# A change to a kernel

A Trainium2 kernel in raw Bass. Each change is traced through the code before it is run; then its result is given, and at the end why.

## The inputs

From the reference program:

~~~python
D_MODEL = 1024
BATCH = 1
SEQ = 512
DEPTH = 1
HEAD_DIM = 64
N_HEADS = 8
N_KV_HEADS = 2
GROUP = N_HEADS // N_KV_HEADS
WINDOW = 128
BLOCK = 128
ATTN_SCALE = HEAD_DIM ** -0.5
ATTN_WIDTH = N_HEADS * HEAD_DIM
KV_WIDTH = N_KV_HEADS * HEAD_DIM
CONV_GROUPS = 8
CONV_WIDTH = CONV_GROUPS * 64
CONV_K = 3
IN_WIDTH = ATTN_WIDTH + 2 * KV_WIDTH + 3 * CONV_WIDTH + 2 * D_MODEL
D_FF = 2816
FFN_CONV_K = 3
NORM_EPS = 1e-5
DEPTH_2 = 2
CHUNK = 64
MIX_WIDTH = D_MODEL
ATT_HEADS = 8
ATT_HEAD_DIM = 64
ATT_WIDTH = ATT_HEADS * ATT_HEAD_DIM
LEFT_CHUNKS = 8
BAND = (LEFT_CHUNKS + 1) * CHUNK
REL_CLIP = 256
RET_HEADS = 4
RET_HEAD_DIM = 128
RET_WIDTH = RET_HEADS * RET_HEAD_DIM
SPLIT_WIDTHS = (ATT_WIDTH, ATT_WIDTH, ATT_WIDTH, ATT_WIDTH,
                RET_WIDTH, RET_WIDTH, RET_WIDTH, RET_WIDTH)
IN_WIDTH_2 = sum(SPLIT_WIDTHS)
EPS = 1e-6
ROPE_BASE = 10000.0
NEG_INF = -1e30
_drawn_inputs = setup_inputs
def setup_inputs(seed=0):
    out = dict(first_inputs(seed))
    for name, value in second_inputs(seed + 1).items():
        if name != "x":
            out[name + "_2"] = value
    return out
def setup_inputs(seed=0):
    import zlib
    import numpy as np
    out = dict(_drawn_inputs(seed))
    spreads = {}
    factors = {'sinks': 7.599, 'ffn_norm': 2.922, 'rel_bias_2': 8.0, 'final_gain_2': 2.867}
    for name, (base, spread) in spreads.items():
        noise = np.random.default_rng([zlib.crc32(name.encode()), seed]).standard_normal(out[name].shape)
        drawn = base * np.exp(spread * noise) if base else spread * noise
        out[name] = __import__('jax').numpy.asarray(drawn.astype(out[name].dtype))
    for name, factor in factors.items():
        out[name] = (out[name] * factor).astype(out[name].dtype)
    return out
~~~

## The kernel

This version passes the check below. Parts that the changes do not touch are left out, as marked.

~~~python
from contextlib import ExitStack
import numpy as np
import concourse.bass as bass
from concourse import mybir
F32 = mybir.dt.float32
F32R = mybir.dt.float32r
I32 = mybir.dt.int32
ALU = mybir.AluOpType
ACT = mybir.ActivationFunctionType
P = 128
SEQ = 512
NB = SEQ // P
D = 1024
KT = D // P
# ... lines 15 to 25 left out
LAYERS = 2
# ... lines 27 to 37 left out
ATT2_SLOTS = [92 + 16 * (r // 2) + 12 * (r % 2) for r in range(len(ROUNDS2) + 3)]
# ... lines 39 to 77 left out
def two_pi_parts(scale):
    rest, parts = 2 * np.pi * scale, []
    for _ in range(5):
        unit = 2.0 ** (np.floor(np.log2(rest)) - 8)
# ... lines 82 to 89 left out
):
# ... lines 91 to 101 left out
    ident = keep("ident", [P, P], F32)
# ... lines 103 to 119 left out
    squares = keep("squares", [P, 2, SEQ], F32)
# ... lines 121 to 133 left out
    r_tok = keep("r_tok", [P, 2, NB], F32)
# ... lines 135 to 137 left out
    def at(name, shape, dt, kb):
        size = int(np.prod(shape[1:])) * 4
        end = region + int(kb * K) + size
        assert end <= 229344, (name, end - 229344)
        return nc.alloc_sbuf_tensor_at(name, shape, dt, offset=region + int(kb * K))
# ... lines 143 to 164 left out
    blocks_turned = at("blocks_turned", [P, 4, SEQ], F32, 80)
# ... lines 166 to 172 left out
    val_y = squares
# ... lines 174 to 192 left out
    angle = at("angle", [P, SEQ], F32, 88)
    gained = at("gained", [P, 2, SEQ], F32, 88)
    turns_i = nc.alloc_sbuf_tensor_at("turns_i", [P, SEQ], I32, offset=squares_at)
# ... lines 196 to 201 stand in the diff
    def soft1(r, half):
        return soft1_pair[r % 2][:, half, :]
    def soft2(r, half):
# ... lines 205 to 211 left out
    def mixed_columns(n, step):
        return slice((2 * (n % 2) + step) * P, (2 * (n % 2) + step + 1) * P)
# ... lines 214 to 223 left out
    def round_banks(n):
        return (aux[2], main[3]) if n % 2 else (aux[0], aux[1])
    def spans(steps, blocks):
        at, placed = 0, []
        for t, b in steps:
            width = P * len(blocks(b))
            placed.append((t, b, blocks(b), slice(at, at + width)))
# ... lines 231 to 243 left out
    def states(head):
        return squares[:, head % 2, 0:STATES * P]
    def sem(name):
        return nc.alloc_semaphore(name)
# ... lines 248 to 294 left out
    probs_ready = sem("probs_ready")
# ... lines 296 to 298 left out
    probs_turned = sem("probs_turned")
# ... lines 300 to 335 left out
    y_ready = sem("y_ready")
    angle_ready = sem("angle_ready")
    rotary_ready = sem("rotary_ready")
# ... lines 339 to 345 stand in the diff
    left_ready = sem("left_ready")
    right_added = sem("right_added")
    right_squared = sem("right_squared")
    right_ready = sem("right_ready")
# ... lines 350 to 354 left out
    class Steps:
# ... lines 356 to 363 left out
        def enter_pass(self, passes_before, per_pass):
            self.first = self.n
            self.counts = {self.n + j: self.engine.snap(passes_before * per_pass + (self.n + j))
                           for j in range(1, per_pass + 1)}
        def leave_loop(self, passes):
            self.n, self.counts = self.first + passes * (self.n - self.first), {}
# ... lines 370 to 372 left out
        return taps[:].rearrange("p (j g i c) -> p j g i c", j=3, g=2, c=2)[:, j, :, bass.ds(i, 1), :]\
            .rearrange("p j g i c -> p j g (i c)")
# ... lines 375 to 383 stand in the diff
        return u >= ROWS or u >= IN2 and (u - IN2) % LAYER_UNITS < VALUE_UNITS
    def raw_unit(u):
# ... lines 386 to 394 left out
    def _(sp):
        moves = [((ATT1_SLOTS[r] + 16) / 8, r, turned1(r // 2)) for r in range(0, len(ROUNDS1), 2)]
        for layer in range(LAYERS):
            moves += [(IN2 + LAYER_UNITS * layer + (ATT2_SLOTS[r] + 16) / 8,
                       len(ROUNDS1) + len(ROUNDS2) * layer + r, turned2(r // 2)) for r in range(0, len(ROUNDS2), 2)]
        def move_blocks(n, turned):
            sp.wait_ge(probs_turned, 2 * n + 4)
            if n >= 4:
                sp.wait_ge(mixed, n - 2)
            for a in range(4):
                for b in range(4):
# ... lines 406 to 412 stand in the diff
        def panel(n, first, second):
            moves_before(n)
            if n >= 2:
                sp.wait_ge(lo_ready, 2 * n - 2)
            load(n % 2, first, second)
        def load(slot, first, second):
            sp.dma_start(raw[:, slot, 0:4, :], first).then_inc(raw_loaded[slot], 16)
            sp.dma_start(raw[:, slot, 4:8, :], second).then_inc(raw_loaded[slot], 16)
        def projection(n, w, c0):
            panel(n, tile_rows(w, 0, 4, c0, 256), tile_rows(w, 4, 4, c0, 256))
        def x_chunk(c):
            sp.dma_start(x_rows[:, :, 256 * c:256 * c + 256],
                         x[0, :, 256 * c:256 * c + 256].rearrange("(b p) d -> p b d", p=P))\
                .then_inc(x_loaded[c], 16)
        def small_loads():
            rows = lambda v: v.rearrange("(t p) -> t p", p=P)
            sp.dma_start(vec_rows[C_BIN:C_FFN, :], rows(b_in[0])).then_inc(vec_loaded, 16)
            sp.dma_start(vec_rows[C_FFN:C_FIN, :], rows(ffn_norm[0])).then_inc(vec_loaded, 16)
            sp.dma_start(vec_rows[C_FIN:C_GAIN, :], rows(final_norm)).then_inc(vec_loaded, 16)
            sp.dma_start(vec_rows[C_GAIN:C_FGAIN, :],
                          norm_gain_2.rearrange("l (t p) -> (l t) p", p=P)).then_inc(vec_loaded, 16)
            sp.dma_start(vec_rows[C_FGAIN:C_CONV, :], rows(final_gain_2)).then_inc(vec_loaded, 16)
            sp.dma_start(vec_rows[C_CONV:N_COLS, :],
                          conv_w[0].rearrange("j (t p) -> (j t) p", p=P)).then_inc(vec_loaded, 16)
            sp.dma_start(tap_rows[:], ffn_conv_w[0].rearrange("j (t c) -> (j t) c", c=P)
                          .rearrange("(a p) c -> p a c", a=2)).then_inc(vec_loaded, 16)
            sp.dma_start(sink_cols[:], sinks.to_broadcast((P, 8))).then_inc(vec_loaded, 16)
            sp.dma_start(bias_rows[:], rel_bias_2.rearrange("l h r -> (l h) r")).then_inc(bias_loaded, 16)
            sp.dma_start(consts[:], constants[:, RET_HEADS * SEQ:])\
                .then_inc(const_loaded, 16)
        FIRST_PIECES = ((0, 2), (2, 2), (4, 4))
        def first_panel(i, piece):
            k, n = FIRST_PIECES[piece]
            rows = tile_rows(w_in[0], k, n, IN1_TILES[2 * i] * P, 256)
            sp.dma_start(raw[:, i, k:k + n, :], rows)\
# ... lines 448 to 459 left out
        for i in range(2, 17):
            projection(i, w_in[0], IN1_TILES[2 * i] * P)
            if i == 6:
                sp.wait_ge(band_ready, 1)
                sp.dma_start(band_rows, band[:]).then_inc(band_stored, 16)
# ... lines 465 to 469 left out
        with sp.Fori(0, FF_PASSES) as i:
            counts = snapped(sp, [4 * i + UP - 2, 4 * i + UP])
            columns = snapped(sp, [256 * i, 256 * i + D_FF])
            for part in range(2):
                halves = [w_up[0][512 * j:512 * j + 512, bass.ds(columns[part], 256)]
                          .rearrange("(k p) c -> p k c", p=P) for j in range(2)]
                sp.wait_ge(lo_ready, counts[part])
                load((UP // 2 + part) % 2, *halves)
        for i in range(11):
            pair = []
            for j in (2 * i, 2 * i + 1):
                half, k = j // 11, 2 * (j % 11)
                rows = tile_rows(w_down[0], k, 2, 512 * half, 512)
                pair.append(rows.rearrange("p k (c n) -> p k c n", c=2))
            n = DOWN // 2 + i
            sp.wait_ge(lo_ready, 2 * n - 2)
            for j in range(2):
                dst = raw[:, n % 2, 4 * j:4 * j + 4, :].rearrange("p (k c) n -> p k (c n)", c=2)
                src = pair[j].rearrange("p k c n -> p k (c n)")
                sp.dma_start(dst, src).then_inc(raw_loaded[n % 2], 16)
        def rows_panel(n, w, pair, column):
            moves_before(n)
            sp.wait_ge(lo_ready, 2 * n - 2)
# ... lines 493 to 495 left out
        for layer in range(LAYERS):
# ... lines 497 to 506 left out
        sp.wait_ge(rotated, 8 * LAYERS)
        sp.dma_start(gain_row[:], final_gain_2.rearrange("(a d) -> a d", a=1).to_broadcast((P, D)))\
            .then_inc(gain_loaded, 16)
        for b in range(NB):
            rows = slice(b * P, (b + 1) * P)
            sp.wait_ge(right_ready, b + 1)
            sp.dma_start(out[0, rows, 512:], out_rows[:, b, 512:]).then_inc(out_stored, 16)
            if b < NB - 1:
                sp.wait_ge(left_ready, b + 1)
                sp.dma_start(out[0, rows, 0:512], out_rows[:, b, 0:512]).then_inc(out_stored, 16)
        sp.wait_ge(out_stored, 32 * NB)
    @block.tensor
    def _(pe):
        def products(u, bank, rows, right_hi, right_lo, first, last, waits=None):
# ... lines 521 to 532 left out
        def project(u, phase, between=None, hi=x_hi, lo=x_lo, ready=x_ready, wait=False):
            operands_wait(u)
            bank = all_banks[main_bank(u)][:]
# ... lines 536 to 570 left out
        def mix(n, spans, value, turned):
# ... lines 572 to 575 left out
            for step, (t, b, blocks, columns) in enumerate(spans):
                for j, kb in enumerate(blocks):
                    for half in range(2):
                        rows = slice(64 * half, 64 * half + 64)
# ... lines 580 to 584 left out
        def score(n, spans, queries, keys):
            for t, b, blocks, columns in spans:
                query = queries[:, t, b * P:(b + 1) * P]
                key = keys(t)[:, blocks[0] * P:(blocks[-1] + 1) * P]
                for half in range(2):
                    if n >= 2 and columns.start == 0:
                        pe.wait_ge(peaked, 2 * (n - 2) + half + 1)
                    rows = slice(64 * half, 64 * half + 64)
# ... lines 593 to 608 left out
        pe.transpose(aux[3][:, 0:KT], vec_rows[0:KT, :], ident[0:KT, 0:KT]).then_inc(vec_turned, 1)
# ... lines 610 to 632 left out
        def first_products(u, k):
# ... lines 634 to 638 left out
            done = products(u, main[u][:], [k], [x_hi[:, k, :]], [x_lo[:, k, :]], False, k == KT - 1)
# ... lines 640 to 655 left out
        pe.transpose(aux[0][:, 0:N_COLS], vec_rows[:], ident[0:N_COLS, 0:N_COLS])
        for a in range(2):
            done = pe.transpose(aux[0][:, 128 + 66 * a:194 + 66 * a], tap_rows[:, a, :],
                                ident[0:66, 0:66])
# ... lines 660 to 680 left out
        for u in range(BRANCH, OUT1):
# ... lines 682 to 686 left out
            products(u, main[u % 4][:], range(4), [attn_hi[:, k, :] for k in range(4)],
# ... lines 688 to 699 left out
        with pe.Fori(1, FF_PASSES) as i:
            weights = snapped(pe, [4 * i + UP + part + 1 for part in range(4)])
            banks = snapped(pe, [4 * i + UP + part - 3 for part in range(4)])
            for part in range(4):
# ... lines 704 to 706 left out
                products(u, main[u % 4][:], range(KT), [x_hi[:, k, :] for k in range(KT)],
                         [x_lo[:, k, :] for k in range(KT)], True, True).then_inc(unit_done, 1)
        for u in range(DOWN, IN2):
            panel, c = divmod(u - DOWN, 2)
            pe.wait_ge(lo_ready, u + 1)
            for j in (2 * panel, 2 * panel + 1):
# ... lines 713 to 716 left out
                for ch in range(2):
                    bank = (main if half else aux)[2 * c + ch][:]
                    done = products(u, bank, [4 * (j % 2) + ch, 4 * (j % 2) + 2 + ch],
# ... lines 720 to 736 stand in the diff
                attention_slot(r, len(ROUNDS1) + len(ROUNDS2) * layer, rounds2, q2, lambda t: k2[:, t, :],
                               lambda t, kb, half: v2[:, kb, t * P + 64 * half:t * P + 64 * half + 64],
                               turned2)
            def ret_score(head, n):
# ... lines 741 to 749 left out
                for b in range(STATES):
                    done = pe.transpose(block_of(aux[1], b + 1), block_of(rk[:, head, :], b), ident[:])
# ... lines 752 to 774 left out
            def ret_turn(head, n):
# ... lines 776 to 778 left out
                for b in range(NB):
                    done = pe.transpose(block_of(aux[3], b), block_of(rq[:, head, :], b), ident[:])
# ... lines 781 to 799 left out
            def value_products(u, b, k):
                bank = main[b][:]
                hi, lo = weight_rows(u, k)
                x, rest = [t[:, k, b * P:(b + 1) * P] for t in (x_hi, x_lo)]
                pe.matmul(bank, x, hi, start=k == 0, stop=False)
                pe.matmul(bank, rest, hi, start=False, stop=False)
                return pe.matmul(bank, x, lo, start=False, stop=k == KT - 1)
            for i in range(VALUE_UNITS):
# ... lines 808 to 825 left out
                if i == 1:
                    sum_norm((3 + layer) * KT, 2 - layer)
                if i == 3:
# ... lines 829 to 836 stand in the diff
                    if 8 * i + k in ATT2_SLOTS:
                        slot2(ATT2_SLOTS.index(8 * i + k))
# ... lines 839 to 846 stand in the diff
                    for k in range(KT - 1):
                        if u == u0 + 32:
                            pe.wait_ge(y_ready, KT * layer + k + 1)
                        products(u, main[u % 4][:], [k], [y_hi[:, k, :]], [y_lo[:, k, :]], k == 0, False)
# ... lines 851 to 853 left out
                for u in (u0 + 32, u0 + 33):
                    products(u, main[u % 4][:], [KT - 1], [y_hi[:, KT - 1, :]], [y_lo[:, KT - 1, :]],
# ... lines 856 to 858 left out
        def row_products(v, b, k):
            u, bank = ROWS + v, (main if v < 4 else aux)[b][:]
            hi, lo = weight_rows(u, k)
            y, rest = [t[:, k, b * P:(b + 1) * P] for t in (y_hi, y_lo)]
            pe.matmul(bank, y, hi, start=k == 0, stop=False)
            pe.matmul(bank, rest, hi, start=False, stop=False)
            return pe.matmul(bank, y, lo, start=False, stop=k == KT - 1)
        for v in range(6):
            pe.wait_ge(lo_ready, ROWS + v + 1)
            for k in (2 * (v % 4), 2 * (v % 4) + 1):
                if v < 4:
                    pe.wait_ge(y_ready, KT * (LAYERS - 1) + k + 1)
                for b in range(NB):
                    if k == 0 and v == 0:
                        pe.wait_ge(bank_empty, emptied(ROWS - NB + b))
# ... lines 874 to 883 left out
    def _(act):
# ... lines 885 to 887 left out
        def preload(function):
            act.activation(unused[:], ident[:, 0:1], function)
        act.wait_ge(ident_ready, 1)
        preload(ACT.Copy)
        def split(u, loaded=None, done=None):
# ... lines 893 to 898 left out
            act.activation(w_hi[:, u % 4, :, :], raw_unit(u), ACT.Copy).then_inc(hi_ready, 1)
        def input_tile(n, k, gain):
            act.activation(x_hi[:, k, :], h[:, k, :], ACT.Copy, scale=gain).then_inc(x_hi_ready, 1)
            square(n, k)
        def square(n, k, two=False):
# ... lines 904 to 911 left out
            act.activation(squares[:, n % 2, :], h[:, k, :], ACT.Square)\
                .then_inc(sq_ready, 1)
        def norm_root(index, norms):
            act.wait_ge(norm_inverted, index + 1)
            act.activation(r_tok[:, 0:norms, :], r_tok[:, 0:norms, :], ACT.Sqrt).then_inc(root_ready, 1)
        def spread(index, target):
            act.wait_ge(factor_spread, index + 1)
            act.activation(target, aux[3][:], ACT.Copy).then_inc(factor_ready, 1)
        def exps(n, r, spans, soft, sinks=False):
            for half in range(2):
                act.wait_ge(peak_ready, 2 * n + half + 1)
                for step, (t, b, blocks, columns) in enumerate(spans):
                    which = (slice(None), n % 2, half, slice(step, step + 1))
# ... lines 925 to 942 left out
        def split_piece(u, piece):
            act.wait_ge(raw_loaded[u // 2] if piece == 2 else piece_loaded[u // 2][piece], 16)
            rows = (slice(0, 2), slice(2, 4), slice(4, 8))[piece]
            act.activation(w_hi[:, u, rows, :], raw[:, u // 2, rows, (u % 2) * P:(u % 2 + 1) * P],
                           ACT.Copy).then_inc(hi_ready if piece == 2 else half_hi, 1)
# ... lines 948 to 980 left out
        def attn_round(t):
            act.wait_ge(mixed_read, 2 * t + 2)
            act.activation(attn_hi[:, t, :], q1[:, t, :], ACT.Copy).then_inc(attn_hi_ready, 1)
        for u in range(IN1, BRANCH):
# ... lines 985 to 996 left out
            if u < 6:
                act.wait_ge(bank_empty, u + 1)
                row = q1[:, u, :] if u < 4 else k_raw[:] if u == 4 else v_raw[:]
# ... lines 1000 to 1007 left out
                else:
                    act.activation(row, row, ACT.Identity, bias=bias).then_inc(biased, 1)
            if u == 9:
                act.wait_ge(v_turned, 1)
                turned_v = aux[3][:].rearrange("p (b g d) -> p b g d", b=NB, g=2)
                act.activation(v_rows[:], turned_v, ACT.Copy).then_inc(v_ready, 1)
# ... lines 1014 to 1017 left out
            if u in (11, 12, 17, 18):
                t = (11, 12, 17, 18).index(u)
                act.wait_ge(conv_made, t + 1)
                act.activation(conv_hi[:, t, :], conv_f[:], ACT.Copy).then_inc(conv_hi_ready, 1)
# ... lines 1022 to 1032 left out
        for u in range(BRANCH, OUT1):
# ... lines 1034 to 1039 left out
            act.activation(merged_hi[:, m, :], gates[:, m, :], ACT.Copy).then_inc(merged_hi_ready, 1)
# ... lines 1041 to 1054 left out
        def finish_value(part, k, count):
            act.wait_ge(g_made, count)
            act.activation(g_hi[:, bass.ds(k, 1), :].rearrange("p k s -> p (k s)"), val_y[:, part, :],
                           ACT.Copy).then_inc(g_hi_ready, 1)
# ... lines 1059 to 1096 left out
        for u in range(DOWN, IN2):
# ... lines 1098 to 1105 left out
            if panel in (5, 10):
                n0 = (0 if panel == 5 else 4) + 2 * c
                for n in (n0, n0 + 1):
                    k = DOWN_ORDER[n]
                    act.wait_ge(bank_empty, DOWN + n + 1)
                    act.activation(x_hi[:, k, :], h[:, k, :], ACT.Copy, scale=gg[:, k:k + 1])\
# ... lines 1112 to 1116 left out
        for layer in range(LAYERS):
# ... lines 1118 to 1124 left out
            def ret_slot(r, layer=layer):
                head, phase = divmod(r, 4)
                n = 4 * layer + head
                if phase >= 1 and head < RET_HEADS:
                    act.wait_ge(ret_state_made, STATES * n + phase)
                    act.activation(block_of(states(head), phase - 1), aux[1][:, 0:P], ACT.Copy)\
                        .then_inc(ret_state_ready, 1)
                if phase == 0 and 1 <= head <= RET_HEADS:
                    act.wait_ge(ret_read, n)
                    for b in range(NB):
                        done = act.activation(block_of(decayed[:, (head - 1) % 2, :], b),
                                              block_of(rq[:, head - 1, :], b), ACT.Square,
                                              accum_out=r_tok[:, 0, b:b + 1])
                    done.then_inc(ret_squared, 1)
                if phase == 2 and head >= 1:
                    act.wait_ge(ret_inverted, n)
                    act.activation(r_tok[:, 0, :], r_tok[:, 0, :], ACT.Sqrt).then_inc(ret_root_ready, 1)
                if phase == 0 and head >= 2:
                    act.wait_ge(ret_turned, n - 1)
                    act.activation(rq[:, head - 2, :], aux[3][:], ACT.Copy).then_inc(ret_normed, 1)
            def slot(s, layer=layer):
                for r, steps_before in enumerate(ATT2_SLOTS):
                    if 4 * s < steps_before <= 4 * s + 4:
                        slot2(r)
                for r in range(0, len(ROUNDS2), 2):
                    if 4 * s < ATT2_SLOTS[r] + DIVIDED_AFTER <= 4 * s + 4:
# ... lines 1151 to 1159 left out
            for i in range(32):
                u = u0 + i
                if i == 3:
                    act.wait_ge(root_ready, 3 + layer)
                    for b in range(NB):
# ... lines 1165 to 1168 left out
                        act.activation(v2[:, b, :], main[b][:], ACT.Copy,
                                       scale=r_tok[:, 1 - layer, b:b + 1]).then_inc(bank_empty, 1)
                slot(2 * i)
                if 17 <= i < 25:
                    n = 8 * layer + i - 17
                    act.wait_ge(bank_empty, emptied(u - 1))
                    if n >= 2:
                        act.wait_ge(rotated, n - 1)
                    act.activation(swapped(n)[0:64, :], straight(n)[64:128, :], ACT.Copy)
# ... lines 1178 to 1187 stand in the diff
                if i < 31:
                    split(u + 4)
                if i == 1:
# ... lines 1191 to 1200 left out
                if i >= 25:
                    t = i - 25
                    act.wait_ge(y_made, 8 * layer + t + 1)
                    act.activation(y_hi[:, t, :], gate2[:, (u - 1) % 4, :], ACT.Copy)\
                        .then_inc(y_hi_ready, 1)
            act.wait_ge(y_made, 8 * layer + 8)
            act.activation(y_hi[:, 7, :], gate2[:, (u0 + 31) % 4, :], ACT.Copy).then_inc(y_hi_ready, 1)
            split(u0 + 35)
            if layer < LAYERS - 1:
                for i in range(8):
                    u = u0 + 32 + i
                    act.wait_ge(unit_done, u + 1)
                    split(u + 4)
# ... lines 1214 to 1220 stand in the diff
            act.wait_ge(unit_done, ROWS + v + 1)
            split(ROWS + v + 4)
        for b in range(NB):
# ... lines 1224 to 1226 left out
        for b in range(NB):
# ... lines 1228 to 1231 left out
                steps.settle()
            square_rows(1, b).then_inc(right_squared, 1)
            act.wait_ge(row_inverted, b + 1)
# ... lines 1235 to 1241 stand in the diff
    @block.vector
    def _(dve):
        steps = Steps(dve, vector_step)
# ... lines 1245 to 1253 left out
        def input_rest(n, k, gain):
            dve.wait_ge(x_hi_ready, n + 1)
            dve.scalar_tensor_tensor(x_lo[:, k, :], h[:, k, :], gain, x_hi[:, k, :].bitcast(F32),
                                     ALU.mult, ALU.subtract).then_inc(x_ready, 1)
        def invert_norm(index, eps, two=False):
            dve.wait_ge(norm_summed, index + 1)
            steps.then(dve.tensor_scalar(r_tok[:, 0, :], aux[3][:, 0:NB], eps, None, ALU.add))
            steps.settle()
            if two:
                steps.then(dve.scalar_tensor_tensor(r_tok[:, 1, :], r_tok[:, 0, :], EPS2,
                                                    aux[3][:, NB:2 * NB], ALU.mult, ALU.add))
                steps.settle()
            norms = slice(0, 2 if two else 1)
            dve.reciprocal(r_tok[:, norms, :], r_tok[:, norms, :]).then_inc(norm_inverted, 1)
        def make_diagonal(which, ready=diagonal_ready):
            for b in range(NB):
                steps.then(dve.tensor_scalar(diag_hi[:, b, :], ident[:], r_tok[:, which, b:b + 1], None,
                                             ALU.mult))
            steps.settle()
            for b in range(NB):
                done = dve.scalar_tensor_tensor(diag_lo[:, b, :], ident[:], r_tok[:, which, b:b + 1],
                                                diag_hi[:, b, :].bitcast(F32), ALU.mult, ALU.subtract)
            done.then_inc(ready, 1)
        def apply_factor(u, target, scale=None):
            if scale is None:
                dve.tensor_tensor(target, all_banks[main_bank(u)][:], factor[:], ALU.mult).then_inc(bank_empty, 1)
            else:
                dve.scalar_tensor_tensor(target, all_banks[main_bank(u)][:], scale, factor[:], ALU.mult, ALU.mult)\
                    .then_inc(bank_empty, 1)
        def soften(n, r, spans, table, scale, start, soft):
            for half in range(2):
# ... lines 1285 to 1287 left out
                for step, (t, b, blocks, columns) in enumerate(spans):
                    done = dve.tensor_tensor_reduce(
                        soft(r, half)[:, columns], round_banks(n)[half][:, columns], table(t, b, half), scale,
                        start(t, half), ALU.add, ALU.max, peak[:, n % 2, half, step:step + 1])
                done.then_inc(peaked, 1)
            for half in range(2):
                dve.wait_ge(peaked, 2 * n + half + 1)
                steps_of = slice(0, len(spans))
                dve.tensor_scalar(neg_peak[:, n % 2, half, steps_of], peak[:, n % 2, half, steps_of],
                                  -1.0, None, ALU.mult).then_inc(peak_ready, 1)
        def read_mixed(n, target):
            dve.wait_ge(mixed, n - n % 2 + 2)
            columns = slice(mixed_columns(n, 0).start, mixed_columns(n, target.shape[1] - 1).stop)
            mixed_rows = aux[3][:, columns].rearrange("p (e s) -> p e s", s=P)
            dve.tensor_copy(target, mixed_rows).then_inc(mixed_read, 1)
        def subtract_from_sinks(n, spans):
# ... lines 1304 to 1307 left out
            dve.tensor_tensor(sink_exp[:, n % 2, :, 0:steps_of], neg_peak[:, n % 2, :, 0:steps_of],
                              sinks_of.to_broadcast((P, 2, steps_of)), ALU.add).then_inc(sinks_less, 1)
        def find_shares(n, spans, with_sink):
            for half in range(2):
                dve.wait_ge(exp_ready, 2 * n + half + 1)
            which = (slice(None), n % 2, slice(None), slice(0, len(spans)))
            if with_sink:
                dve.wait_ge(sinks_exp, n + 1)
                steps.then(dve.tensor_tensor(total[which], total[which], sink_exp[which], ALU.add))
                steps.settle()
            dve.reciprocal(share[which], total[which]).then_inc(shares_ready, 1)
        def turn(n, r, spans, soft):
# ... lines 1320 to 1324 left out
            if n == 0:
                steps.then(dve.memset(blocks_turned[:, :, 0:2 * P].rearrange("p b (h c) -> p b h c", h=2)
                                      [:, :, :, width // 4:], 0.0))
                steps.settle()
            for half in range(2):
                dve.wait_ge(probs_ready, 2 * n + half + 1)
                places = blocks_turned[:, :, part_at(n, half):part_at(n, half) + width // 4]
# ... lines 1332 to 1337 stand in the diff
            dve.wait_ge(hi_ready if piece == 2 else half_hi, u + 1 + FIRST_UNITS * (piece == 1))
            rows = (slice(0, 2), slice(2, 4), slice(4, 8))[piece]
            dve.tensor_tensor(w_lo[:, u, rows, :], raw[:, u // 2, rows, (u % 2) * P:(u % 2 + 1) * P],
                              w_hi[:, u, rows, :].bitcast(F32), ALU.subtract)\
                .then_inc(lo_ready if piece == 2 else half_lo, 1)
        def rest_x(k):
            dve.wait_ge(x_hi_ready, k + 1)
            dve.scalar_tensor_tensor(x_lo[:, k, :], aux[k % 4][:], cols[:, C_MIX + k:C_MIX + k + 1],
                                     x_hi[:, k, :].bitcast(F32), ALU.mult, ALU.subtract)\
# ... lines 1347 to 1370 left out
        dve.tensor_tensor(gg[:], cols[:, C_FIN:C_FIN + KT], cols[:, C_GAIN:C_GAIN + KT], ALU.mult)\
# ... lines 1372 to 1394 left out
        def convolve(t, slot):
# ... lines 1396 to 1403 left out
            steps.then(dve.scalar_tensor_tensor(conv_in[:, 2:], cc[:, slot, :], bias_c, cx[:, slot, :],
                                                ALU.add, ALU.mult))
            steps.settle()
            steps.then(dve.tensor_scalar(conv_f[:], conv_in[:, 2:], tap(2), None, ALU.mult))
            for j in (1, 0):
                steps.settle()
                steps.then(dve.scalar_tensor_tensor(conv_f[:], conv_in[:, j:SEQ + j], tap(j), conv_f[:],
                                                    ALU.mult, ALU.add))
            steps.settle()
            dve.scalar_tensor_tensor(conv_f[:], cb[:, slot, :], bias_b, conv_f[:], ALU.add, ALU.mult)\
# ... lines 1414 to 1464 left out
        def add_residual(u, k, bank):
            dve.tensor_tensor(h[:, k, :], bank, h[:, k, :], ALU.add).then_inc(bank_empty, 1)
# ... lines 1467 to 1482 left out
        def convolve_ff(part, bank, tile, pair):
            target = (gate_y if part < 2 else val_y)[:, part % 2, :]
            tap = lambda j: early_taps[:, j, part // 2, part % 2:part % 2 + 1]
            dve.wait_ge(bank_empty, bank)
# ... lines 1487 to 1490 left out
            dve.scalar_tensor_tensor(target, up_in[:, part % 2, 0:SEQ], tap(0), target,
                                     ALU.mult, ALU.add).then_inc(up_made, 1)
            if part >= 2:
                dve.wait_ge(up_made, tile)
                dve.wait_ge(silu_ready, pair)
                dve.tensor_tensor(target, target, gate_y[:, part % 2, :], ALU.mult).then_inc(g_made, 1)
# ... lines 1497 to 1547 left out
        def rotary_step(step):
# ... lines 1549 to 1556 left out
            else:
# ... lines 1558 to 1567 left out
                dve.tensor_scalar(cos_t[:], turns_f[:], -1.0, float(np.float32(np.pi / 2)),
                                  ALU.mult, ALU.add).then_inc(angle_ready, 1)
# ... lines 1570 to 1602 left out
        for layer in range(LAYERS):
            u0 = IN2 + LAYER_UNITS * layer
            def slot2(r, layer=layer):
                first = len(ROUNDS1) + len(ROUNDS2) * layer
                if r == 0:
                    dve.wait_ge(masked, layer + 1)
# ... lines 1609 to 1614 left out
            def ret_slot(r, layer=layer):
# ... lines 1616 to 1620 left out
                if phase == 0 and head < RET_HEADS:
                    split_blocks = lambda tile: tile.rearrange("p (b s) -> p b s", s=P)
                    dve.wait_ge(ret_scored, n + 1)
                    dve.tensor_tensor(split_blocks(decayed[:, head % 2, :]), split_blocks(aux[0][:]),
                                      decay[:, head:head + 1, 0:P].to_broadcast((P, NB, P)), ALU.mult)\
# ... lines 1626 to 1628 left out
                    dve.tensor_tensor(split_blocks(key_rows(head)), split_blocks(aux[1][:, P:]),
                                      fall.rearrange("p (b o) -> p b o", o=1).to_broadcast((P, STATES, P)),
                                      ALU.mult).then_inc(ret_k_ready, 1)
                    dve.tensor_tensor(rq[:, head, P:], rq[:, head, P:], decay[:, head, P:], ALU.mult)\
                        .then_inc(ret_q_ready, 1)
                if phase == 1 and head >= 1:
                    dve.wait_ge(ret_squared, n)
                    steps.then(dve.tensor_scalar(r_tok[:, 0, :], r_tok[:, 0, :], 1.0 / RET_DIM, EPS2,
                                                 ALU.mult, ALU.add))
                    steps.settle()
                    dve.reciprocal(r_tok[:, 0, :], r_tok[:, 0, :]).then_inc(ret_inverted, 1)
                if phase == 3 and head >= 1:
                    dve.wait_ge(ret_root_ready, n)
                    for b in range(NB):
                        done = dve.tensor_scalar(block_of(rq[:, head - 1, :], b), block_of(rq[:, head - 1, :], b),
                                                 r_tok[:, 0, b:b + 1], None, ALU.mult)
                    done.then_inc(ret_scaled, 1)
            def slot(s):
                for r, steps_before in enumerate(ATT2_SLOTS):
                    if 4 * s < steps_before <= 4 * s + 4:
                        slot2(r)
                for r in range(0, len(ROUNDS2), 2):
                    if 4 * s < ATT2_SLOTS[r] + SHARES_AFTER <= 4 * s + 4:
# ... lines 1652 to 1657 left out
            def rotate_straight(n):
                dve.wait_ge(swap_ready, n + 1)
                dve.tensor_tensor(straight(n), straight(n), cos_t[:], ALU.mult)\
                    .then_inc(straight_ready, 1)
            def gate_tile(t, u, layer=layer):
# ... lines 1663 to 1666 left out
                dve.tensor_tensor(gate2[:, u % 4, :], gate2[:, u % 4, :], source, ALU.mult)\
# ... lines 1668 to 1672 left out
            for i in range(32):
# ... lines 1674 to 1678 left out
                if i == 7:
                    for b in range(NB):
# ... lines 1681 to 1684 left out
                        dve.tensor_scalar(rv[:, b, :], main[b][:], r_tok[:, 1 - layer, b:b + 1], None,
                                          ALU.mult).then_inc(bank_empty, 1)
# ... lines 1687 to 1700 left out
                        dve.wait_ge(rotated, n - 1)
                    apply_factor(u, straight(n))
                else:
# ... lines 1704 to 1709 stand in the diff
                if i < 31:
                    split(u + 4)
                if i == 1:
# ... lines 1713 to 1720 left out
                if layer == 0 and 6 <= i < 14:
# ... lines 1722 to 1725 left out
                    dve.scalar_tensor_tensor(h[:, k, :], h[:, k, :], cols[:, C_FIN + k:C_FIN + k + 1],
                                             swapped_pair[:, 0, :], ALU.mult, ALU.mult)
# ... lines 1728 to 1736 left out
            if layer < LAYERS - 1:
                for i in range(8):
# ... lines 1739 to 1741 left out
                    add_residual(u, i, main[u % 4][:])
                    if i >= 1:
                        input_rest(3 * KT + i - 1, i - 1, cols[:, C_GAIN + KT + i - 1:C_GAIN + KT + i])
# ... lines 1745 to 1763 stand in the diff
            add_rows(1, b).then_inc(right_added, 1)
            dve.wait_ge(right_squared, b + 1)
            steps.then(dve.scalar_tensor_tensor(r_tok[:, 0, b:b + 1], row_sums[:, 0, b:b + 1], EPS2,
                                                row_sums[:, 1, b:b + 1], ALU.add, ALU.add))
# ... lines 1768 to 1775 stand in the diff
        pool.memset(mean[:], 1.0 / D).then_inc(mean_ready, 1)
        steps.then(pool.memset(ident[:], 0.0))
        steps.then(pool.memset(ones[:].bitcast(F32), 1.0))
        steps.then(pool.memset(window[:], 0.0))
        steps.settle()
        pool.affine_select(out=ident[:], in_=ident[:], compare_op=ALU.not_equal, fill=1.0, base=0,
# ... lines 1782 to 1789 left out
        def gather(n0, norms_read):
            for k in range(KT):
                tile = squares[:, k % 2, :]
# ... lines 1793 to 1797 left out
                else:
                    pool.wait_ge(sq_added, n0 + k)
                    pool.tensor_tensor(sum_sq[:, 0, :], sum_sq[:, 0, :], tile, ALU.add)\
                        .then_inc(sq_added, 1)
        def keep_corners(n, turned):
            pool.wait_ge(probs_turned, 2 * n + 4)
            if n >= 4:
                pool.wait_ge(mixed, n - 2)
            for a in range(4):
                rows = slice(32 * a, 32 * a + 32)
# ... lines 1808 to 1813 stand in the diff
        gather(KT, 1)
        pool.wait_ge(merged_ready, KT)
        pool.wait_ge(unit_done, UP)
        pool.memset(up_in[:, :, 0:2], 0.0).then_inc(ident_ready, 1)
        gather(2 * KT, 2)
# ... lines 1819 to 1824 stand in the diff
                for r in {0: (0, 2, 4), 2: (6,), 4: (8,)}.get(n % 8, ()):
                    keep_corners(len(ROUNDS1) + len(ROUNDS2) * layer + r, turned2(r // 2))
                pool.wait_ge(swap_ready, n + 1)
                if n == 0:
                    pool.wait_ge(rotary_ready, 2)
                steps.then(pool.tensor_tensor(swapped(n), swapped(n), sin_t[:], ALU.mult))
# ... lines 1831 to 1836 left out
                pool.tensor_tensor(target, straight(n), swapped(n), ALU.add).then_inc(rotated, 1)
            if layer < LAYERS - 1:
# ... lines 1839 to 1862 left out
~~~

## The check

Each version is built for the chip and then run in the instruction-level simulator with its race detector on. The run must end, and the outputs must be finite and agree with the reference within bounds. A version can fail by a data race, a semaphore race, a deadlock, NaN or inf, wrong values, a read of memory that it has not written, or a refusal by the build. The simulator fills memory that was never written with NaN and refuses most reads of bytes that still belong to an earlier tile.

## Change 1, to the kernel above

~~~diff
--- before.py
+++ after.py
@@ -196,6 +196,7 @@
     turns_f = nc.alloc_sbuf_tensor_at("turns_f", [P, SEQ], F32, offset=squares_at + 4 * SEQ)
     out_rows = at("out_rows", [P, NB, D], F32, 28)
     gain_row = at("gain_row", [P, D], F32, 76)
+    left_rows = at("left_rows", [P, NB, 512], F32, 80)
     main = [nc.alloc_psum_tensor(f"main{i}", [P, SEQ], F32) for i in range(4)]
     aux = [nc.alloc_psum_tensor(f"aux{i}", [P, SEQ], F32) for i in range(4)]
     all_banks = main + aux
@@ -339,7 +340,8 @@
     masked = sem("masked")
     gain_loaded = sem("gain_loaded")
     h_turned = sem("h_turned")
-    h_copied = sem("h_copied")
+    h_moved = sem("h_moved")
+    h_corners_ready = sem("h_corners_ready")
     rows_done = sem("rows_done")
     left_added = sem("left_added")
     left_gained = sem("left_gained")
@@ -375,9 +377,13 @@
     def tile_rows(w, k0, kn, c0, cn):
         return w[k0 * P:(k0 + kn) * P, c0:c0 + cn].rearrange("(k p) c -> p k c", p=P)
     ROWS = IN2 + LAYER_UNITS * (LAYERS - 1) + 32
-    TURN_H = 3
+    TURN_H = (3, 7)
+    def h_half(half):
+        return h[:, 4 * half:4 * half + 4, :]
     def h_rows(half, b):
-        return h[:, 4 * half:4 * half + 4, b * P:(b + 1) * P]
+        return h_half(half).rearrange("p a (k b i) -> p b k a i", k=4, b=NB)[:, b, :, :, :]
+    def out_half(half, b):
+        return out_rows[:, b, 512 * half:512 * half + 512]
     def turned_count(n):
         return 192 * (n // 4 + 1)
     def in_rows(u):
@@ -406,7 +412,18 @@
                     if a != b:
                         sp.dma_start(turned[32 * b:32 * b + 32, a, :], blocks_turned[32 * a:32 * a + 32, b, :])\
                             .then_inc(turned_ready[n // 2 % 2], 16)
+        h_moves = [(ROWS - 32 + TURN_H[half] + 2, half) for half in range(2)]
+        def move_h(half):
+            sp.wait_ge(h_turned, 4 * half + 4)
+            for a in range(4):
+                for b in range(4):
+                    if a != b:
+                        sp.dma_start(h_half(half)[32 * b:32 * b + 32, a, :], blocks_turned[32 * a:32 * a + 32, b, :])\
+                            .then_inc(h_moved, 16)
         def moves_before(n):
+            while h_moves and h_moves[0][0] < 2 * n - 6:
+                unit, half = h_moves.pop(0)
+                move_h(half)
             while moves and moves[0][0] < 2 * n - 6:
                 unit, r, turned = moves.pop(0)
                 move_blocks(r, turned)
@@ -720,17 +737,9 @@
                                     [g_hi[:, k, :], g_hi[:, k + 1, :]], [g_lo[:, k, :], g_lo[:, k + 1, :]],
                                     k == 0, k == FT - 2)
             done.then_inc(unit_done, 1)
-        def turn_h(k):
-            if k >= 2:
-                pe.wait_ge(h_copied, k - 1)
-            for b in range(NB):
-                done = pe.transpose(aux[k % 2][:, b * P:(b + 1) * P], h[:, k, b * P:(b + 1) * P], ident[:])
-            done.then_inc(h_turned, 1)
         for layer in range(LAYERS):
             u0 = IN2 + LAYER_UNITS * layer
             def slot2(r, layer=layer, u0=u0):
-                if r == 0 and layer == LAYERS - 1:
-                    pe.wait_ge(h_copied, KT)
                 for t in range(4):
                     if t in [step[0] for m in rounds_scored(r, ROUNDS2) for step in ROUNDS2[m]]:
                         pe.wait_ge(bank_empty, emptied(u0 + KEY_UNITS[t]))
@@ -829,8 +838,6 @@
                     spread_factor(2 + 2 * layer)
                 if i == 5 and layer == 0:
                     spread_factor(3)
-                if layer == LAYERS - 1 and i >= TURN_H:
-                    turn_h(i - TURN_H)
             for i in range(VALUE_UNITS, 32):
                 u = u0 + i
                 def between(k, i=i):
@@ -839,8 +846,6 @@
                     if k % 4 == 0 and 2 * i + k // 4 - 1 >= 43:
                         ret_slot(2 * i + k // 4 - 1 - 43)
                 project(u, 2 + layer, between)
-                if layer == LAYERS - 1 and TURN_H <= i < TURN_H + KT:
-                    turn_h(i - TURN_H)
             if layer < LAYERS - 1:
                 for u in (u0 + 32, u0 + 33):
                     operands_wait(u)
@@ -1178,10 +1183,6 @@
                     act.activation(swapped(n)[64:128, :], straight(n)[0:64, :], ACT.Copy)\
                         .then_inc(swap_ready, 1)
                 slot(2 * i + 1)
-                if layer == LAYERS - 1 and TURN_H <= i < TURN_H + KT:
-                    k = i - TURN_H
-                    act.wait_ge(h_turned, k + 1)
-                    act.activation(h[:, k, :], aux[k % 2][:], ACT.Copy).then_inc(h_copied, 1)
                 if i == 31:
                     preload(ACT.Silu)
                 act.wait_ge(unit_done, u + 1)
@@ -1214,7 +1215,7 @@
                     act.wait_ge(bank_empty, emptied(u))
                     input_tile((3 + layer) * KT + i, i, cols[:, C_GAIN + KT + i:C_GAIN + KT + i + 1])
         def square_rows(half, b):
-            return act.activation(squares[:, half, :].rearrange("p (k c) -> p k c", c=P), h_rows(half, b),
+            return act.activation(squares[:, half, :], out_half(half, b),
                                   ACT.Square, scale=1.0 / 32, accum_out=row_sums[:, half, b:b + 1])
         preload(ACT.Sqrt)
         for v in range(4):
@@ -1235,7 +1236,7 @@
             act.activation(r_tok[:, 0, b:b + 1], r_tok[:, 0, b:b + 1], ACT.Sqrt).then_inc(row_root, 1)
             act.wait_ge(row_root, b + 1)
             act.wait_ge(left_gained, b + 1)
-            act.activation(out_rows[:, b, 0:512], out_rows[:, b, 0:512], ACT.Copy,
+            act.activation(out_half(0, b), left_rows[:, b, :], ACT.Copy,
                            scale=r_tok[:, 0, b:b + 1]).then_inc(left_ready, 1)
         act.wait_ge(left_ready, NB)
         act.dma_start(out[0, (NB - 1) * P:, 0:512], out_rows[:, NB - 1, 0:512]).then_inc(out_stored, 16)
@@ -1332,6 +1333,15 @@
                 dve.transpose(places.rearrange("p b (k i) -> p k b i", i=32),
                               soft(r, half)[:, 0:width].rearrange("p (k b j) -> p k b j", b=4, j=32))\
                     .then_inc(probs_turned, 1)
+        def turn_h(half, first):
+            if half:
+                dve.wait_ge(h_moved, 192)
+                dve.wait_ge(h_corners_ready, 1)
+            for k in (first, first + 1):
+                places = blocks_turned[:].rearrange("p t (k b i) -> p t k b i", k=4, b=NB)[:, :, k, :, :]
+                dve.transpose(places.rearrange("p t b i -> p b t i"),
+                              h_half(half)[:, k, :].rearrange("p (b t j) -> p b t j", t=4, j=32))\
+                    .then_inc(h_turned, 1)
         dve.wait_ge(vec_turned, 1)
         dve.tensor_copy(cols[:, C_MIX:C_MIX + KT], aux[3][:, 0:KT]).then_inc(cols_ready, 1)
         def split_piece(u, piece):
@@ -1704,6 +1714,10 @@
                     if i >= 28:
                         dve.wait_ge(y_ready, 8 * layer + i - 27)
                     apply_factor(u, gate2[:, u % 4, :])
+                if layer == LAYERS - 1:
+                    for half in range(2):
+                        if i in (TURN_H[half], TURN_H[half] + 1):
+                            turn_h(half, 2 * (i - TURN_H[half]))
                 if 8 * i + 8 in ATT2_SLOTS:
                     for m in rounds_turned(ATT2_SLOTS.index(8 * i + 8), rounds2):
                         turn(len(ROUNDS1) + len(ROUNDS2) * layer + m, m, rounds2[m], soft2)
@@ -1745,19 +1759,19 @@
                 dve.wait_ge(bank_empty, emptied(u0 + 39))
                 input_rest(3 * KT + 7, 7, cols[:, C_GAIN + KT + 7:C_GAIN + KT + 8])
         def add_rows(half, b):
-            bank = (aux if half else main)[b][:].rearrange("p (k c) -> p k c", c=P)
-            return dve.tensor_tensor(h_rows(half, b), bank, h_rows(half, b), ALU.add)
-        def wide(row):
-            return row.rearrange("p (k c) -> p k c", c=P)
+            wide = lambda row: row.rearrange("p (k a i) -> p k a i", a=4, i=32)
+            return dve.tensor_tensor(wide(out_half(half, b)), wide((aux if half else main)[b][:]),
+                                     h_rows(half, b), ALU.add)
         for v in range(4):
             dve.wait_ge(unit_done, ROWS + v + 1)
             split(ROWS + v + 4)
-        dve.wait_ge(h_copied, KT)
+        dve.wait_ge(h_moved, 2 * 192)
+        dve.wait_ge(h_corners_ready, 2)
         dve.wait_ge(gain_loaded, 16)
         for b in range(NB):
             add_rows(0, b).then_inc(left_added, 1)
             dve.wait_ge(left_added, b + 1)
-            dve.tensor_tensor(wide(out_rows[:, b, 0:512]), h_rows(0, b), wide(gain_row[:, 0:512]), ALU.mult)\
+            dve.tensor_tensor(left_rows[:, b, :], out_half(0, b), gain_row[:, 0:512], ALU.mult)\
                 .then_inc(left_gained, 1)
         for b in range(NB):
             dve.wait_ge(rows_done, b + 1)
@@ -1768,8 +1782,8 @@
             steps.settle()
             dve.reciprocal(r_tok[:, 0, b:b + 1], r_tok[:, 0, b:b + 1]).then_inc(row_inverted, 1)
             dve.wait_ge(row_root, b + 1)
-            dve.scalar_tensor_tensor(wide(out_rows[:, b, 512:]), h_rows(1, b), r_tok[:, 0, b:b + 1],
-                                     wide(gain_row[:, 512:]), ALU.mult, ALU.mult).then_inc(right_ready, 1)
+            dve.scalar_tensor_tensor(out_half(1, b), out_half(1, b), r_tok[:, 0, b:b + 1],
+                                     gain_row[:, 512:], ALU.mult, ALU.mult).then_inc(right_ready, 1)
     @block.gpsimd
     def _(pool):
         steps = Steps(pool, pool_step)
@@ -1808,6 +1822,13 @@
                 done = pool.tensor_copy(turned[rows, a, :], blocks_turned[rows, a, :])
             done.then_inc(corners_ready, 1)
             pool.wait_ge(corners_ready, n // 2 + 1)
+        def keep_h_corners(half):
+            pool.wait_ge(h_turned, 4 * half + 4)
+            for a in range(4):
+                rows = slice(32 * a, 32 * a + 32)
+                done = pool.tensor_copy(h_half(half)[rows, a, :], blocks_turned[rows, a, :])
+            done.then_inc(h_corners_ready, 1)
+            pool.wait_ge(h_corners_ready, half + 1)
         gather(0, 0)
         for r in range(0, len(ROUNDS1), 2):
             keep_corners(r, turned1(r // 2))
@@ -1819,6 +1840,10 @@
         for layer in range(LAYERS):
             pool.wait_ge(rel_loaded, 16 * (layer + 1))
             pool.memset(rel[0:64, :, 0:64], MASKED).then_inc(masked, 1)
+            if layer == LAYERS - 1:
+                pool.wait_ge(masked, LAYERS)
+                for half in range(2):
+                    keep_h_corners(half)
             for n in range(8 * layer, 8 * layer + 8):
                 if n % 8 in (2, 4):
                     pool.wait_ge(rotated, n)
~~~

### Trace

1. Hunks in order:
- `left_rows`: new SBUF name, 8 KiB at 80 KiB.
- Semaphores: `h_copied` removed; `h_moved` and `h_corners_ready` added.
- `TURN_H = (3, 7)`; `h_half` and `out_half` views added, `h_rows` changed.
- SP: `move_h` issues 12 DMAs per half from `blocks_turned` into `h`, called from `moves_before`.
- PE: `turn_h` removed, with its use of `aux[0]`/`aux[1]` and its `h_copied` waits.
- ACT: the `h` copy is removed. `square_rows` reads `out_half`, and the left scaling reads `left_rows`.
- DVE: `turn_h` transposes `h` into `blocks_turned` at i = 3, 4, 7, 8 of layer 1. The row tail is rewritten.
- Pool: `keep_h_corners` copies the diagonal blocks, ahead of layer 1's rotary loop.

2. Space. `blocks_turned` is [P,4,512] F32, 8192 bytes, at 80 to 88 KiB. `left_rows` has the same size and offset, so it aliases exactly that tile. `gain_row` takes 76 to 80 and `out_rows` 28 to 44. The top of the region does not move.

3. Is the permutation right? For partition 32a+q, column 128b+32t+j, tile k, the 32×32 transpose puts the value at `blocks_turned[32a+j, t, 128k+32b+q]`. The move writes `h_half[32t+j, a, :]` from `blocks_turned[32a+j, t, :]`. `h_rows` then reads (k, a, i) at block b, which is feature 128k+32a+i for token 32t+j. That matches the bank's column order. The diagonal case a = t is the Pool copy. Values are correct.

4. Counts. Each DVE `turn_h` call makes 2 increments: `h_turned` is 4 after i=4 and 8 after i=8, matching `4 * half + 4`. A half moves 12 DMAs of 16, so 192. The second set is issued only after `h_turned` 8, and DVE reaches that only past `dve.wait_ge(h_moved, 192)`. No increment of the second set can fill the first count.

5. Could SP and DVE block each other? Half 0 has unit u0+5, so it is issued before the panel with 2n = u0+12. SP's earlier wait is `lo_ready` u0+8, met by DVE's `split(u0+7)` at i=3. The `h_turned` 4 follows at i=4. DVE at i=7 needs `h_moved` 192, whose issue needs nothing later than i=4. Half 1 has unit u0+9, so it precedes panel 2n = u0+16. The panel before it waits `lo_ready` u0+12, met at i=7. No cycle appears.

6. Who last used `blocks_turned` before i=3 of layer 1? Layer 0's attention pairs did. Their moved results feed `mixed`, which `read_mixed` makes DVE wait for, so by layer 1 those reads are over. Is the half 0 to half 1 reuse covered? DVE waits `h_moved` 192 and `h_corners_ready` 1 before the write at i=7. That pair closes it.

7. What overwrites `blocks_turned` after half 1? Attention does, in layer 1, through `turn`:
`dve.transpose(places..., soft(r, half)...)`, where `places = blocks_turned[:, :, part_at(n, half):...]`.
`ATT2_SLOTS` runs 92, 104, 108, 120, ... The DVE branch `if 8 * i + 8 in ATT2_SLOTS` first fires at 104, i=12. Pair r=0 is due to be moved at unit (92+16)/8 = 13.5, consistent with its rounds turned at i=12. The body of `rounds_turned` is left out.

8. Has half 1 been read out by then? SP reads with `sp.dma_start(h_half(half)[...], blocks_turned[32 * a:32 * a + 32, b, :]).then_inc(h_moved, 16)`, issued after `h_turned` 8. The waits on `h_moved` are `192` in `turn_h(1)` and `2 * 192` just before the row tail. Nothing printed waits for 384 between i=8 and i=12. The opening lines of `turn` (1320 to 1324) are left out. They are unchanged by the diff, and the name `h_moved` did not exist before it, so they cannot wait on it.

9. Is there an indirect order? The turn at i=12 stands before that trip's `split(u + 4)`, so DVE's latest split is u0+15, from the panel with 2n = u0+14. SP issues that panel before `move_h(1)`. So not even the issue of the half 1 moves is implied. If the turn instead came at i=14, DVE would have consumed panel u0+16, issued after the moves. The Trainium skill's page "DMA: Bandwidth & Descriptors" says completion is not FIFO per issuing engine, and only the full increment shows completion. Nor does a later `raw_loaded` close it before the turn at i=12, since DVE has by then consumed no panel issued after the moves.

10. Is the Pool read covered? `keep_h_corners(1)` reads `blocks_turned[rows, a, :]` after `h_turned` 8 and raises `h_corners_ready` to 2. DVE waits for 2 only at the tail. Pool's layer 1 `rotated` increments come after this read, but the rotary tiles begin at about i=16 (ACT swaps them at `17 <= i < 25`), after i=12. `masked` is incremented before the copy. The first layer 1 turn therefore has no shown order after this read either.

11. Is it only a slow-DMA hazard? Four projection units separate i=8 from i=12, so the bytes would usually be out in time and the values right. The race check asks for an order between accesses, and elapsed time gives none.

12. Are the moves into `h` safe against old readers? ACT's `square` of layer 1's norm reads `h`. Its result passes Pool's sums, PE's `sum_norm` at i=1 and DVE's `norm_summed` wait, before i=3. The `h` scaling at 6 ≤ i < 14 is `layer == 0` only.

13. The tail. `add_rows(0, b)` writes `out_half(0, b)`; DVE waits `left_added` b+1 before reading it into `left_rows`. ACT waits `left_gained` before overwriting `out_half(0, b)`. `left_rows` overlays `blocks_turned` after `h_moved` 384 and `h_corners_ready` 2, and all attention reads have fed `y` by then. `add_rows(1, b)` is followed by `right_added` and `right_squared` before the in-place scaling. One PSUM input and one SBUF input are legal for DVE.

14. The removed PE waits on `h_copied` guarded `aux[0]`/`aux[1]` against the old copies; both sides are gone.

15. Weighing: layout, counts and tail hold. The fault is a write-after-read on `blocks_turned`. Layer 1's first attention turn on DVE is not ordered after the half 1 DMA reads, nor after Pool's corner reads. No deadlock or wrong layout precedes it. The forecast is a data race on `blocks_turned`, with the remaining doubt lying in the omitted opening of `turn`.

Verdict before the run: it fails with a data race (chance of passing: 22 in 100).

### Result

The version failed with a data race.

~~~text
RaceCondition: Single-core race (core 0)
WRITE(blocks_turned_102) without proper synchronization with prior op READ(blocks_turned_102) which is Pool instruction #105, but this WRITE is only synchronized with Pool instructions through #104.
Prior Instruction I-9988 :  PL TensorCopy wait:S[h_turned]>=8 out=[dt.float32@h_56_set+2048:[[4096, 32], [1, 512]]] in=[dt.float32@blocks_turned_102_set:[[2048, 32], [1, 512]]] 
Current Instruction I-9272 : DVE StreamTranspose wait:S[probs_ready]>=37 out=[dt.float32@blocks_turned_102_set:[[2048, 128], [32, 4], [512, 4], [1, 32]]] in=[dt.float32@soft2_pair0_120_set:[[1024, 128], [1, 512]]]  update:S[probs_turned]++1
~~~

## Trying a fix

Steps 7 to 10 found this fault. The Current line's `probs_ready`>=37 is `2 * n + half + 1` with n = 18, half 0, in `turn`. The Prior line's `h_turned`>=8, writing `h` at +2048, is `keep_h_corners(1)`, Pool #105. A repair needs `h_corners_ready` 2 and `h_moved` 384 before layer 1's first turn; inside `turn`, they cover whichever slot calls it.

~~~diff
--- before.py
+++ after.py
@@ -1324,4 +1324,7 @@
                 dve.wait_ge(corners_ready, before // 2 + 1)
             width = spans[-1][3].stop
+            if n == len(ROUNDS1) + len(ROUNDS2) * (LAYERS - 1):
+                dve.wait_ge(h_moved, 2 * 192)
+                dve.wait_ge(h_corners_ready, 2)
             if n == 0:
                 steps.then(dve.memset(blocks_turned[:, :, 0:2 * P].rearrange("p b (h c) -> p b h c", h=2)
~~~

Both readers of the half 1 blocks now finish before the first layer 1 turn, and DVE order carries this to later turns. No count changes. The new risk is a deadlock, but `move_h(1)` goes out before panel 2n = u0+16, behind `lo_ready` u0+12 and `h_turned` 8, both met by i=8; Pool's copy needs only the latter. The remaining doubt is an ordering in the rewritten tail or a left-out SP wait. Chance of passing: 84 in 100.

The patched version passed the check.

The run confirms that nothing else fails the check once the two waits stand in `turn`; it was not run on a chip. The patch cures the fault: both sets of reads end before the tile is rewritten. It gives up the overlap of half 1's moves and corner copies with that turn. That n = 18 is the first round turned in layer 1 rests on the left-out lengths of the round lists and body of `rounds_turned`; the pass bears it out. Pool's copy needs more than `h_turned` 8: in Pool's order it also stands behind `rel_loaded` 32 and `masked` 2, and the run shows that these are met. No run tested the `h_moved` wait alone. The same two waits before the row tail now order nothing further and could go.

## Why change 1 failed

The deciding rule comes from the check's race detector: a write must be ordered after every earlier read of the same bytes. Before the change `h` was turned through `aux[0]` and `aux[1]` under `h_copied`, so the attention pairs alone used `blocks_turned`, and the kernel's waits for them, such as the one on `corners_ready` in the opening of `turn`, were enough.

On a chip the engines run independently, as the Trainium skill's overview says, so late reads could send probabilities into `h`; how often is not run.

The trace in hindsight. The forecast was right. Step 10 found the reported pair, and steps 7 to 9 the same gap for the SP moves; with `u0` even, 2n > u0+15 gives the panel at u0+16, while DVE has split only through u0+15 before the turn at i = 12. Steps 7 and 8 leaned on the left-out body of `rounds_turned` and opening of `turn`; the result settles that nothing there orders the Pool read. The patched version keeps the layout, the counts 192 and 8, and the whole tail, which supports steps 3 to 5 and 13 in the simulator. The DMA half of the finding is unnamed by the message, but the repair waits for it too.

To carry over. When a change borrows a scratch tile for an extra transfer, check that the next writer of that tile, here the first attention `turn`, is ordered after every reader of it, directly or through other waits, Pool copies and DMAs alike; a wait placed at the final consumer of the moved data is too late for the reuse when that consumer comes after the next writer, as here.
